# A change to a kernel

A Trainium2 kernel in Tile for eight cores. Each change is traced through the code before it is run; then its result is given, and at the end why.

## The inputs

From the reference program:

~~~python
D_MODEL = 1024
BATCH = 1
SEQ = 2048
DEPTH = 1
N_META = 16
SWA_HEADS = 8
SWA_KV_HEADS = 2
SWA_HEAD_DIM = 64
SWA_WIDTH = SWA_HEADS * SWA_HEAD_DIM
SWA_KV_WIDTH = SWA_KV_HEADS * SWA_HEAD_DIM
WINDOW = 128
GLA_HEADS = 4
GLA_WIDTH = D_MODEL - SWA_WIDTH
GLA_V_DIM = GLA_WIDTH // GLA_HEADS
GLA_K_DIM = GLA_V_DIM // 2
GLA_K_WIDTH = GLA_HEADS * GLA_K_DIM
GLA_GATE_RANK = 16
GLA_TAU = 16.0
GLA_CHUNK = 64
D_FF = ((8 * D_MODEL + 3 * 256 - 1) // (3 * 256)) * 256
LN_EPS = 1e-5
RMS_EPS = 1e-6
ALPHA = (2.0 * DEPTH) ** 0.25
BETA = (8.0 * DEPTH) ** -0.25
IN_SPLITS = (SWA_WIDTH, SWA_KV_WIDTH, SWA_KV_WIDTH,
             GLA_K_WIDTH, GLA_K_WIDTH, GLA_WIDTH,
             GLA_WIDTH, GLA_GATE_RANK)
D_IN = int(sum(IN_SPLITS))
NEG_INF = -1e30
kernel_name = "hymba_gla_swa_sink_alibi_deepnorm"
_drawn_inputs = setup_float32
def setup_float32(seed: int = 0) -> dict:
    key = jax.random.key(0)
    ks = jax.random.split(key, 20)
    f32 = jnp.float32
    nrm = lambda k, shape, s: jax.random.normal(k, shape, dtype=f32) * s
    col_scale = np.ones((D_IN,), dtype=np.float32)
    off = np.concatenate([[0], np.cumsum(IN_SPLITS)])
    col_scale[off[2]:off[3]] = BETA
    col_scale[off[5]:off[6]] = BETA
    return {
        "x": nrm(ks[0], (BATCH, SEQ, D_MODEL), 1.0),
        "meta_tokens": nrm(ks[1], (N_META, D_MODEL), 1.0),
        "ln_in_g": 1.0 + nrm(ks[2], (D_MODEL,), 0.02),
        "ln_in_b": nrm(ks[3], (D_MODEL,), 0.02),
        "w_in": nrm(ks[4], (DEPTH, D_MODEL, D_IN), D_MODEL ** -0.5) * jnp.asarray(col_scale),
        "b_in": nrm(ks[5], (DEPTH, D_IN), 0.02),
        "w_gate_lr2": nrm(ks[6], (DEPTH, GLA_GATE_RANK, GLA_K_WIDTH), GLA_GATE_RANK ** -0.5),
        "b_gate_lr2": nrm(ks[7], (DEPTH, GLA_K_WIDTH), 0.1),
        "attn_sinks": nrm(ks[8], (DEPTH, SWA_HEADS), 0.5),
        "gla_norm_g": 1.0 + nrm(ks[9], (DEPTH, GLA_V_DIM), 0.02),
        "w_out": nrm(ks[10], (DEPTH, D_MODEL, D_MODEL), BETA * D_MODEL ** -0.5),
        "ln1_g": 1.0 + nrm(ks[11], (DEPTH, D_MODEL), 0.02),
        "ln1_b": nrm(ks[12], (DEPTH, D_MODEL), 0.02),
        "w_ffn_gate": nrm(ks[13], (DEPTH, D_MODEL, D_FF), D_MODEL ** -0.5),
        "w_ffn_up": nrm(ks[14], (DEPTH, D_MODEL, D_FF), D_MODEL ** -0.5),
        "w_ffn_down": nrm(ks[15], (DEPTH, D_FF, D_MODEL), BETA * D_FF ** -0.5),
        "ln2_g": 1.0 + nrm(ks[16], (DEPTH, D_MODEL), 0.02),
        "ln2_b": nrm(ks[17], (DEPTH, D_MODEL), 0.02),
    }
def setup_float32(seed=0):
    import zlib
    import numpy as np
    out = dict(_drawn_inputs(seed))
    spreads = {}
    factors = {'meta_tokens': 3.889,
     'b_in': 4.463,
     'b_gate_lr2': 5.816,
     'attn_sinks': 8.0,
     'gla_norm_g': 8.0,
     'ln1_g': 2.723,
     'ln1_b': 2.767,
     'ln2_g': 2.86,
     'ln2_b': 2.874}
    for name, (base, spread) in spreads.items():
        noise = np.random.default_rng([zlib.crc32(name.encode()), seed]).standard_normal(out[name].shape)
        drawn = base * np.exp(spread * noise) if base else spread * noise
        out[name] = __import__('jax').numpy.asarray(drawn.astype(out[name].dtype))
    for name, factor in factors.items():
        out[name] = (out[name] * factor).astype(out[name].dtype)
    return out
def setup_inputs():
    return {k: jnp.asarray(v).astype(jnp.bfloat16) for k, v in setup_float32(0).items()}
~~~

## The kernel

This version passes the check below. Parts that the changes do not touch are left out, as marked.

~~~python
import numpy as np
import concourse.bass as bass
import concourse.tile as tile
from concourse import mybir
from concourse.libnrt import PhysicalAddress, get_dma_mask_from_physical, logical_to_physical_core_id
FP32 = mybir.dt.float32
BF16 = mybir.dt.bfloat16
AF = mybir.ActivationFunctionType
ALU = mybir.AluOpType
AX = mybir.AxisListType
ALPHA = 2.0 ** 0.25
LN_EPS = 1e-5
RMS_EPS = 1e-6
TAU = 16.0
GROUPS = [list(range(8))]
def input_shard_spec():
    return {}
def kernel(tc, ins, outs):
    nc = tc.nc
    out = outs[0]
    x = ins["x"]
    b_in = ins["b_in"]
# ... lines 23 to 30 left out
    with ExitStack() as st:
        const = st.enter_context(tc.sbuf_pool(name="const", bufs=1))
        wts = st.enter_context(tc.sbuf_pool(name="wts", bufs=1))
        ps = st.enter_context(tc.psum_pool(name="ps", bufs=1))
        SPLIT = 5
        aT0 = const.tile([128, SPLIT, 256], BF16, name="aT0")
        aTs = [aT0[:, f] for f in range(SPLIT)]
        sgp = st.enter_context(tc.sbuf_pool(name="sgp", bufs=3))
        ET = mybir.EngineType
        h1T = const.tile([128, 8, 256], BF16, name="h1T")
# ... lines 41 to 43 left out
        def mm_ps(name="mm"):
            return ps.tile([128, 512], FP32, name=name, tag="mm", bufs=6)
        def tp_ps(name="tp"):
            return ps.tile([128, 1024], BF16, name=name, tag="tp", bufs=2)
        ACTF = nc.scalar.activation
        man = ExitStack()
        man.enter_context(tc.manual_schedule(engines={ET.PE, ET.Activation, ET.DVE, ET.Pool, ET.SP}))
        every = act.tile([128, 8, 260], BF16, name="every")
        ccs = ExitStack()
        cc1 = ccs.enter_context(tc.collective(replica_groups=GROUPS, shared_outs=[every[:]], sems=1))
        warm = const.tile([128, 1], FP32, name="warm")
        nc.vector.memset(warm[:], 0.0)
        wz = const.tile([128, 512], BF16, name="wz")
        nc.vector.memset(wz[:], 0.0)
        ones = const.tile([1, 128], BF16, name="ones")
        nc.vector.memset(ones[:], 1.0)
        vra = const.tile([34, 128], BF16, name="vra")
        vrb = const.tile([32, 128], BF16, name="vrb")
        nc.vector.memset(vrb[:], 0.0)
        vrc = const.tile([17, 128], BF16, name="vrc")
        hT = act.tile([128, 8, 402], BF16, name="hT")
        nc.vector.memset(hT[:, :, 144:146], 0.0)
        neghalf = const.tile([128, 4], FP32, name="neghalf")
        nc.vector.memset(neghalf[:], -0.5)
        vs = act.tile([128, 3, 2, 65], BF16, name="vs")
        nc.vector.memset(vs[:], 1.0)
        ad = [act.tile([128, 2, 2, 128], BF16, name=f"ad{hh}") for hh in range(2)]
        sbd = act.tile([128, 2, 2, 128], BF16, name="sbd")
        nc.vector.memset(sbd[:], 0.0)
        nsl = const.tile([128, 8], FP32, name="nsl")
        for h in range(8):
            nc.vector.memset(nsl[:, h:h + 1], -(2.0 ** -(h + 1)))
        xo = act.tile([128, 2, 1024], BF16, name="xo")
        xm = act.tile([16, 1024], BF16, name="xm")
        xh = act.tile([128, 1024], BF16, name="xh")
        tab = const.tile([128, 16], FP32, name="tab")
        for arm in tc.SwitchCoreId([ET.SP], n=128):
# ... lines 81 to 85 left out
            nc.sync.dma_start(out=tab[:], in_=table_d[r:r + 1, :].to_broadcast([128, 16]))
        def rows(t, r0, n, src, eng=None):
            (eng or nc.scalar).dma_start(out=t[r0:r0 + n, :], in_=src.rearrange("(a p) -> a p", p=128))
        nc.sync.dma_start(out=xm[:], in_=ins["meta_tokens"][:, :])
# ... lines 90 to 92 left out
        ACTF(out=warm[:], in_=warm[:], func=AF.Softplus)
        ident = const.tile([128, 128], BF16, name="ident")
# ... lines 95 to 97 left out
        wg2 = const.tile([128, 256], BF16, name="wg2")
        nc.gpsimd.memset(wg2[:], 0.0)
        sk = const.tile([128, 8], BF16, name="sk")
# ... lines 101 to 106 left out
        wi = wts.tile([128, 8, 2336], BF16, name="wi", tag="wi")
        w_in_v = w_in[0].rearrange("(k p) e -> p k e", p=128)
        nc.gpsimd.memset(wi[:, :, 2320:2336], 0.0)
        def load_wi(a, b):
            nc.sync.dma_start(out=wi[:, :, a:b], in_=w_in_v[:, :, a:b])
# ... lines 112 to 117 left out
        bb = const.tile([128, 1152], BF16, name="bb")
# ... lines 119 to 125 left out
        wo = wts.tile([128, 8, 1024], BF16, name="wo")
        w_out = ins["w_out"][0]
        def load_wo():
            nc.sync.dma_start(out=wo[:], in_=w_out.rearrange("(k p) c -> p k c", p=128))
        wgu = []
        wgu_src = [ins[nm][0].rearrange("(k p) f -> p k f", p=128) for nm in ("w_ffn_gate", "w_ffn_up")]
        def load_gu(c, t):
            for gi in range(2):
                nc.sync.dma_start(out=t[:, gi, :, :], in_=wgu_src[gi][:, :, c * 256:(c + 1) * 256])
            wgu.append((t, 0))
            wgu.append((t, 1))
        def gu_tile(name="wgu"):
            return wts.tile([128, 2, 8, 256], BF16, name=name, tag="wgu", bufs=4)
        dist = const.tile([128, 2, 274], FP32, name="dist")
# ... lines 140 to 157 left out
        bias = const.tile([128, 2, 8, 274], FP32, name="bias")
        def bias_mul(h, eng):
            if eng == 0:
                nc.vector.tensor_scalar(out=bias[:, :, h, :], in0=dist[:], scalar1=-(2.0 ** -(h + 1)), scalar2=None, op0=ALU.mult)
            else:
                nc.scalar.mul(out=bias[:, :, h, :], in_=dist[:], mul=-(2.0 ** -(h + 1)))
        wps = mm_ps("wps")
        def warm_pe(n):
            for i in range(n):
                nc.tensor.matmul(wps[:], lhsT=wz[:, 0:128], rhs=wz[:], start=True, stop=True)
        warm_pe(12)
        V_LG, V_LB, V_Q, V_K, V_VS, V_QG, V_KG, V_VG, V_GL, V_BG, V_GN, V_1G, V_1B = 0, 8, 16, 20, 21, 22, 24, 26, 34, 35, 37, 38, 46
        vca = const.tile([128, 34], FP32, name="vca")
        vce = const.tile([128, 6], FP32, name="vce")
        vcg = const.tile([128, 2], FP32, name="vcg")
        vcb = const.tile([128, 20], FP32, name="vcb")
        def col(i, p0=0, p1=128, n=1):
            return vca[p0:p1, i:i + n] if i < 34 else vcb[p0:p1, i - 34:i - 34 + n]
        def pow_rs(rs, n=1):
            nc.gpsimd.tensor_tensor(out=rs, in0=rs, in1=neghalf[0:rs.shape[0], 0:n], op=ALU.pow)
        pts = [act.tile([128, 274, 8], BF16, name=f"pt{b}") for b in range(2)]
        junk_v = pts[1][:].rearrange("p k h -> p (k h)")[:, 0:1024]
        def sums_act(src, p):
            mv = wk.tile([128, 2], FP32, name="mva", tag="mva", bufs=3)
            ACTF(out=junk_v[0:p], in_=src, func=AF.Identity, scale=1.0 / 1024, accum_out=mv[0:p, 0:1])
            ACTF(out=junk_v[0:p], in_=src, func=AF.Square, scale=1.0 / 32, accum_out=mv[0:p, 1:2])
            return mv
        def sums_fin(mv, p, eps):
            sq = wk.tile([128, 1], FP32, name="sq", tag="sq", bufs=3)
            nc.vector.tensor_tensor(out=sq[0:p], in0=mv[0:p, 0:1], in1=mv[0:p, 0:1], op=ALU.mult)
            rs = wk.tile([128, 1], FP32, name="rsa", tag="rsa", bufs=3)
            nc.vector.scalar_tensor_tensor(out=rs[0:p], in0=mv[0:p, 1:2], scalar=eps, in1=sq[0:p], op0=ALU.add, op1=ALU.subtract)
            pow_rs(rs[0:p])
            return rs
        def ln_apply(src, p, mv, rs):
            nc.vector.tensor_scalar(out=src, in0=src, scalar1=mv[0:p, 0:1], scalar2=rs[0:p, :],
                                    op0=ALU.subtract, op1=ALU.mult)
        def evac_affine(eng, out_ap, in_ap, g_ap, b_ap):
            if eng == 0:
                nc.vector.tensor_scalar(out=out_ap, in0=in_ap, scalar1=g_ap, scalar2=b_ap,
                                        op0=ALU.mult, op1=ALU.add)
            else:
                ACTF(out=out_ap, in_=in_ap, func=AF.Identity, bias=b_ap, scale=g_ap)
        xs = [xo[:, t, :] for t in range(2)]
        mask8 = const.tile([128, 8], FP32, name="mask8")
        nc.vector.tensor_reduce(out=mask8[:], in_=ident[:].rearrange("p (k h) -> p h k", h=8), axis=AX.X, op=ALU.add)
        def stats(srcs, p):
            stt = wk.tile([128, 2, 6], FP32, name="stt", tag="stt", bufs=4)
            for jj in range(2):
                nc.vector.bn_stats(out=stt[0:p, jj, :], in_=srcs[jj])
            return stt
        def aggr(stt, p):
            mv = wk.tile([128, 2], FP32, name="mv", tag="mv", bufs=4)
            nc.vector.bn_aggr(out=mv[0:p, :], in_=stt[0:p].rearrange("p a b -> p (a b)"))
            return mv
        def rstd(mv, p):
            rs = wk.tile([128, 1], FP32, name="rs", tag="rs", bufs=4)
            nc.vector.tensor_scalar(out=rs[0:p], in0=mv[0:p, 1:2], scalar1=LN_EPS, scalar2=None, op0=ALU.add)
            pow_rs(rs[0:p])
            return rs
        def halves(t):
            return [t[:, 0:512], t[:, 512:1024]]
        st_m = wk.tile([128, 2, 6], FP32, name="stm", tag="stm")
# ... lines 221 to 226 left out
        vca_ps = ps.tile([128, 1024], BF16, name="vca_ps", tag="mm", bufs=6)
        nc.tensor.transpose(vca_ps[:, 0:34], vra[:], ident[0:34, 0:34])
        ln_apply(xs[0], 128, mv_0, rs_0)
        tpo_ = [[tp_ps("tp_own") if t == 0 else ps.tile([128, 1024], BF16, name="tp_ow1", tag="mm", bufs=6)
                 for _ in range(2)] for t in range(2)]
        def tpose_own(t):
            for k in (4, 5, 6, 7, 0, 1, 2, 3):
                nc.tensor.transpose(tpo_[t][k // 4][:, (k % 4) * 128:(k % 4 + 1) * 128], xs[t][:, k * 128:(k + 1) * 128], ident[:])
        KO = (4, 0, 5, 1, 6, 2, 7, 3)
        def evac_own(t, i0, i1):
            for k in KO[i0:i1]:
                evac_affine(k // 4, hT[:, k, 146 + t * 128:274 + t * 128], tpo_[t][k // 4][:, (k % 4) * 128:(k % 4 + 1) * 128],
                            col(V_LG + k), col(V_LB + k))
# ... lines 240 to 253 left out
        nslp = const.tile([128, 8], FP32, name="nslp")
        nc.gpsimd.tensor_scalar(out=nslp[:], in0=nsl[:], scalar1=tab[:, 0:1], scalar2=None, op0=ALU.mult)
        halo_m = const.tile([128, 1], FP32, name="halo_m")
        nc.gpsimd.tensor_scalar(out=halo_m[:], in0=tab[:, 1:2], scalar1=-1.0, scalar2=None, op0=ALU.mult)
        def bias_fix(h0, h1):
            nc.vector.tensor_scalar(out=bias[:, 0, h0:h1, 0:128], in0=bias[:, 0, h0:h1, 0:128],
                                    scalar1=halo_m[:], scalar2=None, op0=ALU.add)
            for blk in range(2):
                m0 = meta_o[blk]
                nc.gpsimd.tensor_tensor(out=bias[:, blk, h0:h1, m0:m0 + 16], in0=bias[:, blk, h0:h1, m0:m0 + 16],
                                        in1=nslp[:, h0:h1].unsqueeze(2).to_broadcast([128, h1 - h0, 16]), op=ALU.add)
                nc.gpsimd.tensor_copy(out=bias[:, blk, h0:h1, m0 + 16:m0 + 17], in_=sk[:, h0:h1].unsqueeze(2))
        def bias_pool(h):
            nc.gpsimd.tensor_scalar(out=bias[:, :, h, :], in0=dist[:], scalar1=-(2.0 ** -(h + 1)), scalar2=None, op0=ALU.mult)
# ... lines 268 to 281 left out
        def projT(cols, r0, r1, m=128):
            p = mm_ps()
            n = r1 - r0
            for k in KO:
                nc.tensor.matmul(p[0:m, 0:n], lhsT=wi[:, k, cols:cols + m], rhs=hT[:, k, r0:r1],
                                 start=(k == KO[0]), stop=(k == KO[7]))
            return p
        def own(tt):
            return slice(146 + tt * 128, 146 + (tt + 1) * 128)
        qT = act.tile([128, 4, 256], BF16, name="qT")
        def q_proj(t, eng):
            p = projT(t * 128, 146, 402)
            if eng == 0:
                nc.vector.tensor_scalar(out=qT[:, t, :], in0=p[:, 0:256], scalar1=col(V_Q + t), scalar2=0.125,
                                        op0=ALU.add, op1=ALU.mult)
            else:
                ACTF(out=qT[:, t, :], in_=p[:, 0:256], func=AF.Identity, scale=0.125, bias=vce[:, t:t + 1])
# ... lines 299 to 301 left out
        vcb_ps = ps.tile([128, 1024], BF16, name="vcb_ps", tag="mm", bufs=6)
# ... lines 303 to 306 left out
        kT = act.tile([128, 2, 402], BF16, name="kT")
        def k_proj(r0, r1):
            return projT(512, r0, r1)
        def k_evac(p, r0, r1):
            for g in range(2):
                gs, ot = slice(g * 64, (g + 1) * 64), slice((1 - g) * 64, (2 - g) * 64)
                ACTF(out=kT[gs, g, r0:r1], in_=p[gs, 0:r1 - r0], func=AF.Identity, bias=col(V_K, g * 64, (g + 1) * 64))
                nc.vector.tensor_copy(out=kT[ot, g, r0:r1], in_=kT[gs, g, r0:r1])
        def v_proj(i0, i1):
            p = mm_ps()
            for i in range(i0, i1):
                c0 = (0, 146, 274)[i]
                for k in KO:
                    nc.tensor.matmul(p[:, (i - i0) * 128:(i - i0 + 1) * 128], lhsT=hT[:, k, c0:c0 + 128], rhs=wi[:, k, 640:768],
                                     start=(k == KO[0]), stop=(k == KO[7]))
            return p
        def v_evac(p, i0, i1):
            n = i1 - i0
            nc.vector.tensor_tensor(out=vs[:, i0:i1, :, 0:64], in0=p[:, 0:n * 128].rearrange("p (i g d) -> p i g d", i=n, g=2),
                                    in1=bb[:, 0:128].rearrange("p (g d) -> p g d", g=2).unsqueeze(1).to_broadcast([128, n, 2, 64]), op=ALU.add)
# ... lines 327 to 339 left out
        for k in KO:
            evac_affine(k // 4, hT[:, k, 0:144], tpx[k // 4][:, k % 4, 0:144], col(V_LG + k), col(V_LB + k))
        qgT = act.tile([128, 2, 256], BF16, name="qgT")
        def qg_proj(ct, eng):
            p = projT(768 + ct * 128, 146, 402)
            if eng == 0:
                nc.vector.tensor_scalar(out=qgT[:, ct, :], in0=p[:, 0:256], scalar1=col(V_QG + ct), scalar2=0.125,
                                        op0=ALU.add, op1=ALU.mult)
            else:
                ACTF(out=qgT[:, ct, :], in_=p[:, 0:256], func=AF.Identity, scale=0.125, bias=vcg[:, ct:ct + 1])
        qg_proj(0, 1)
        qg_proj(1, 0)
        vcc_ps = ps.tile([128, 1024], BF16, name="vcc_ps", tag="mm", bufs=6)
        nc.tensor.transpose(vcc_ps[:, 0:17], vrc[:], ident[0:17, 0:17])
        nc.vector.tensor_copy(out=vcb[:, 3:20], in_=vcc_ps[:, 0:17])
        gnh = const.tile([128, 1], FP32, name="gnh")
        nc.vector.tensor_scalar(out=gnh[:], in0=col(V_GN), scalar1=0.5 / ALPHA, scalar2=None, op0=ALU.mult)
        nbg = act.tile([128, 2], FP32, name="nbg")
        nc.vector.tensor_scalar(out=nbg[:], in0=col(V_BG, n=2), scalar1=-1.0, scalar2=None, op0=ALU.mult)
        p = mm_ps()
        for i, k in enumerate(KO):
            q = i % 4
            nc.tensor.matmul(p[q * 32:(q + 1) * 32, 0:274], lhsT=wi[:, k, 2304:2336], rhs=hT[:, k, 128:402],
                             start=(i < 4), stop=(i >= 4), skip_group_check=True)
        glT = act.tile([128, 274], BF16, name="glT")
        nc.vector.tensor_scalar(out=glT[:], in0=p[:, 0:274], scalar1=col(V_GL), scalar2=None, op0=ALU.add)
        bias_fix(4, 8)
        kp = k_proj(0, 144)
        gps = []
        for ct in range(2):
            gp = mm_ps()
            nc.tensor.matmul(gp[:, 0:274], lhsT=wg2[:, ct * 128:(ct + 1) * 128], rhs=glT[:], start=True, stop=True)
            gps.append(gp)
        k_evac(kp, 0, 144)
        cs = act.tile([128, 2, 274], FP32, name="cs")
        for ct in range(2):
            sp = wk.tile([128, 274], FP32, name="sp", tag="sp")
            ACTF(out=sp[:], in_=gps[ct][:, 0:274], func=AF.Softplus, scale=-1.0, bias=nbg[:, ct:ct + 1])
            for a, b in ((18, 274), (0, 16)):
                nc.vector.tensor_tensor_scan(out=cs[:, ct, a:b], data0=sp[:, a:b], data1=sp[:, a:b], initial=0.0,
                                             op0=ALU.add, op1=ALU.bypass)
        kgT = act.tile([128, 2, 274], BF16, name="kgT")
        kps = [projT(1024 + ct * 128, 128, 402) for ct in range(2)]
        btot = act.tile([128, 2, 2], FP32, name="btot")
        b128 = act.tile([128, 2, 2], FP32, name="b128")
        nc.vector.tensor_scalar(out=btot[:, :, 0:1], in0=cs[:, :, 273:274], scalar1=-1.0 / TAU, scalar2=None, op0=ALU.mult)
        nc.vector.tensor_scalar(out=btot[:, :, 1:2], in0=cs[:, :, 15:16], scalar1=-1.0 / TAU, scalar2=None, op0=ALU.mult)
        for ct in range(2):
            nc.vector.tensor_scalar(out=kgT[:, ct, :], in0=kps[ct][:, 0:274], scalar1=col(V_KG + ct), scalar2=None, op0=ALU.add)
        vp = v_proj(0, 1)
        v_evac(vp, 0, 1)
        for par in range(2):
            nc.vector.tensor_scalar(out=b128[:, :, par:par + 1], in0=cs[:, :, 145:146], scalar1=(2 * par - 1) / TAU, scalar2=None, op0=ALU.mult)
        snd = act.tile([128, 260], BF16, name="snd")
        nc.gpsimd.tensor_copy(out=snd[:, 256:258].unsqueeze(2), in_=btot[:, :, 0:1])
        nc.gpsimd.tensor_tensor(out=snd[:, 258:260].unsqueeze(2), in0=btot[:, :, 0:1], in1=snd[:, 256:258].unsqueeze(2), op=ALU.subtract)
        dms = []
        for ct in range(2):
            b = cs[:, ct, 18:274]
            bc = b.rearrange("p (c t) -> p c t", c=4)
            rf = wk.tile([128, 4, 1], FP32, name="rf", tag="rf")
            nc.gpsimd.tensor_tensor(out=rf[:], in0=bc[:, :, 0:1], in1=bc[:, :, 63:64], op=ALU.add)
            nc.gpsimd.tensor_scalar(out=rf[:], in0=rf[:], scalar1=0.5, scalar2=None, op0=ALU.mult)
            dm = wk.tile([128, 4, 64], FP32, name="dm", tag="dm")
            nc.gpsimd.tensor_tensor(out=dm[:], in0=bc, in1=rf[:].to_broadcast([128, 4, 64]), op=ALU.subtract)
            d1 = wk.tile([128, 2, 2, 64], FP32, name="d1", tag="d1")
# ... lines 406 to 408 left out
        oT = act.tile([128, 8, 256], BF16, name="oT")
        vbd = act.tile([128, 8, 65], BF16, name="vbd")
        def score(blk, h):
            kc = (0, 128)[blk]
            jq, par, g = h // 2, h % 2, h // 4
            sp_ = mm_ps("sc")
            nc.tensor.matmul(sp_[:, 0:274], lhsT=qT[par * 64:(par + 1) * 64, jq, blk * 128:(blk + 1) * 128],
                             rhs=kT[par * 64:(par + 1) * 64, g, kc:kc + 274], start=True, stop=True)
            s_ = wk.tile([128, 274], FP32, name="s", tag="s", bufs=3)
            nm = wk.tile([128, 1], FP32, name="nm", tag="nm", bufs=4)
            nc.vector.tensor_tensor_reduce(out=s_[:], in0=sp_[:, 0:274], in1=bias[:, blk, h, :], scale=-1.0, scalar=3e38,
                                           op0=ALU.add, op1=ALU.min, accum_out=nm[:])
            ACTF(out=pts[blk][:, :, h], in_=s_[:], func=AF.Exp, scale=-1.0, bias=nm[:])
        def scores(blk, g):
            for h in range(4 * g, 4 * g + 4):
                score(blk, h)
        at = {}
        def at_m(blk):
            m0 = meta_o[blk]
            tpm = at[blk, "tm"] = tp_ps("tpm")
            nc.tensor.transpose(tpm[:, 0:128], pts[blk][:, m0:m0 + 16, :].rearrange("p k h -> p (k h)"), ident[:])
        def at_me(blk):
            ptm = wk.tile([128, 128], BF16, name="ptm", tag="ptm")
            (nc.scalar.copy if blk else nc.vector.tensor_copy)(out=ptm[:], in_=at[blk, "tm"][:, 0:128])
            at[blk, "m"] = ptm
            at[blk, "o"] = wk.tile([128, 512], BF16, name="osb", tag="osb")
        def chunks(blk):
            return (((0, 128), 0), ((146, 274), 1)) if blk == 0 else (((18, 146), 1), ((146, 274), 2))
        def at_t(blk, g):
            P = pts[blk]
            tpa = at[blk, g, "t"] = tp_ps("tpa")
            for ci, ((c0, c1), _) in enumerate(chunks(blk)):
                for t in range(4):
                    nc.tensor.transpose(tpa[:, ci * 512 + t * 128:ci * 512 + (t + 1) * 128], P[:, c0:c1, g * 4 + t], ident[:])
        def at_te(blk, g, eng):
            pta = wk.tile([128, 2, 512], BF16, name="pta", tag="pta", bufs=2)
            (nc.vector.tensor_copy if eng == 0 else nc.scalar.copy)(out=pta[:].rearrange("p a b -> p (a b)"), in_=at[blk, g, "t"][:])
            at[blk, g] = pta
        def at_v(blk):
            for g in range(2):
                pta, ptm = at[blk, g], at[blk, "m"]
                o_ps = at[blk, g, "o"] = mm_ps("o_ps")
                for t in range(4):
                    for ci in range(2):
                        nc.tensor.matmul(o_ps[:, t * 65:(t + 1) * 65], lhsT=pta[:, ci, t * 128:(t + 1) * 128],
                                         rhs=vs[:, chunks(blk)[ci][1], g, :], start=(t == 0 and ci == 0), stop=False, skip_group_check=True)
                nc.tensor.matmul(o_ps[:, 0:260], lhsT=ptm[:], rhs=vbd[:, g * 4:(g + 1) * 4, :].rearrange("p h d -> p (h d)"),
                                 start=False, stop=True, skip_group_check=True)
        def at_n(blk):
            osb, P, m0 = at[blk, "o"], pts[blk], meta_o[blk]
            ov = [at[blk, g, "o"][:, 0:260].rearrange("p (t d) -> p t d", t=4) for g in range(2)]
            den = [wk.tile([128, 4, 1], FP32, name="den", tag="den") for g in range(2)]
            for g in range(2):
                nc.vector.tensor_tensor(out=den[g][:], in0=ov[g][:, :, 64:65], in1=P[:, m0 + 16, g * 4:(g + 1) * 4].unsqueeze(2), op=ALU.add)
            for g in range(2):
                nc.vector.reciprocal(out=den[g][:], in_=den[g][:])
            for g in range(2):
                nc.vector.tensor_tensor(out=osb[:, g * 256:(g + 1) * 256].rearrange("p (t d) -> p t d", t=4), in0=ov[g][:, :, 0:64],
                                        in1=den[g][:].to_broadcast([128, 4, 64]), op=ALU.mult)
        def at_o(blk):
            osb = at[blk, "o"]
            tpo = tp_ps("tpo")
            for t in range(4):
                nc.tensor.transpose(tpo[:, t * 128:(t + 1) * 128], osb[:, t * 128:(t + 1) * 128], ident[:])
            ACTF(out=oT[:, 0:4, blk * 128:(blk + 1) * 128], in_=tpo[:, 0:512].rearrange("p (t q) -> p t q", t=4),
                 func=AF.Copy, scale=1.0 / ALPHA)
        ks = act.tile([128, 2, 274], BF16, name="ks")
        es = []
        for ct in range(2):
            e = wk.tile([128, 274], BF16, name="es", tag="es")
# ... lines 479 to 481 left out
        for ct in range(2):
# ... lines 483 to 486 left out
        vg = act.tile([128, 2, 512], BF16, name="vg")
        def vg_proj(tt):
            p = mm_ps()
            for k in KO:
                nc.tensor.matmul(p[:], lhsT=hT[:, k, own(tt)], rhs=wi[:, k, 1280:1792], start=(k == KO[0]), stop=(k == KO[7]))
            nc.vector.tensor_tensor(out=vg[:, tt, :], in0=p[:], in1=bb[:, 128:640], op=ALU.add)
        vg_proj(0)
        kst = act.tile([128, 2, 256], BF16, name="kst")
        kstm = act.tile([16, 256], BF16, name="kstm")
        qi = act.tile([128, 2, 256], BF16, name="qi")
        qm = act.tile([128, 2, 256], BF16, name="qm")
        km = act.tile([128, 2, 256], BF16, name="km")
        x1 = act.tile([128, 2, 256], BF16, name="x1")
        x2 = act.tile([128, 2, 256], BF16, name="x2")
        dec = {}
        def decays_act(ct):
# ... lines 503 to 506 left out
            e1, e2, e3, e4, e = dec[ct] = [wk.tile([128, 256], BF16, name=f"e{i}", tag=f"e{i}") for i in range(5)]
# ... lines 508 to 516 left out
        def decays_mul(ct, eng):
            kk = kgT[:, ct, 18:274]
            e1, e2, e3, e4, e = dec[ct]
            eng.tensor_tensor(out=qm[:, ct, :], in0=qgT[:, ct, :], in1=e1[:], op=ALU.mult)
            eng.tensor_tensor(out=km[:, ct, :], in0=kk, in1=e2[:], op=ALU.mult)
            for par, src in ((0, kk), (1, qgT[:, ct, :])):
                v = lambda a: a.rearrange("p (h c t) -> p h c t", h=2, c=2)[:, :, par, :]
                eng.tensor_tensor(out=v(x1[:, ct, :]), in0=v(src), in1=v(e3[:]), op=ALU.mult)
        def decays_x2(ct, eng):
            kk = kgT[:, ct, 18:274]
            e4 = dec[ct][3]
            eng.tensor_tensor(out=x2[:, ct, 0:128], in0=kk[:, 0:128], in1=e4[:, 0:128], op=ALU.mult)
            eng.tensor_tensor(out=x2[:, ct, 128:256], in0=qgT[:, ct, 128:256], in1=e4[:, 128:256], op=ALU.mult)
        def decays_qi(ct):
            nc.gpsimd.tensor_tensor(out=qi[:, ct, :], in0=qgT[:, ct, :], in1=dec[ct][4][:], op=ALU.mult)
# ... lines 532 to 541 left out
        for ct in range(2):
# ... lines 543 to 549 left out
        def hres(tt):
            for half in range(2):
                hc = slice(half * 512, (half + 1) * 512)
                nc.gpsimd.tensor_tensor(out=hx, in0=xo[:, tt, hc], in1=gbr[0][:, hc], op=ALU.mult)
                nc.gpsimd.tensor_tensor(out=xo[:, tt, hc], in0=hx, in1=gbr[1][:, hc], op=ALU.add)
# ... lines 555 to 562 left out
        def s_mm(tt):
            for ct in range(2):
                for hh in range(2):
                    h = 2 * ct + hh
                    nc.tensor.matmul(s_ps[hh * 64:(hh + 1) * 64, ct * 128:(ct + 1) * 128],
                                     lhsT=kst[:, tt, ct * 128 + hh * 64:ct * 128 + (hh + 1) * 64],
                                     rhs=vg[:, tt, h * 128:(h + 1) * 128], start=(tt == 0 and ct == 0), stop=(tt == 1), skip_group_check=True)
        vm_p = mm_ps()
        def vm_mm(jr):
            for jx in jr:
                cols = (640, 1280, 1408, 1536, 1664)[jx]
                for k in KO:
                    nc.tensor.matmul(vm_p[:, jx * 16:(jx + 1) * 16], lhsT=wi[:, k, cols:cols + 128], rhs=hT[:, k, 128:144],
                                     start=(k == KO[0]), stop=(k == KO[7]))
# ... lines 577 to 587 left out
        wgm = wts.tile([128, 4, 2, 8, 256], BF16, name="wgm", tag="wi")
# ... lines 589 to 592 left out
        vmT = act.tile([128, 4, 16], BF16, name="vmT")
        vrT = act.tile([128, 16, 8], BF16, name="vrT")
# ... lines 595 to 602 left out
        rg = act.tile([128, 2, 512], BF16, name="rg")
        rgp = {}
        def rg_mm(tt, kr=range(8)):
            if tt not in rgp:
                rgp[tt] = mm_ps()
            p = rgp[tt]
            if tt == 1:
                nc.tensor.matmul(p[:], lhsT=ones[:], rhs=bb[0:1, 640:1152], start=True, stop=False)
            for k in [KO[q] for q in kr]:
                nc.tensor.matmul(p[:], lhsT=hT[:, k, own(tt)], rhs=wi[:, k, 1792:2304], start=(k == KO[0] and tt == 0), stop=(k == KO[7]))
        def rg_ev(tt):
            if tt == 0:
                nc.vector.tensor_tensor(out=rg[:, tt, :], in0=rgp[tt][:], in1=bb[:, 640:1152], op=ALU.add)
            else:
                nc.scalar.copy(out=rg[:, tt, :], in_=rgp[tt][:])
        at_t(0, 0)
        at_te(0, 0, 1)
        rg_mm(0, range(0, 3))
        decays_x2(1, nc.gpsimd)
        for ct in range(2):
            decays_qi(ct)
        vgm = act.tile([16, 512], BF16, name="vgm")
# ... lines 625 to 629 left out
        nc.gpsimd.tensor_copy(out=vbd[:, :, 64:65], in_=mask8[:].unsqueeze(2))
        a2 = []
        smeta = act.tile([128, 256], BF16, name="smeta")
        def smeta_f():
            sm_ps = mm_ps("sm_ps")
            for ct in range(2):
                for hh in range(2):
                    h = 2 * ct + hh
                    nc.tensor.matmul(sm_ps[hh * 64:(hh + 1) * 64, ct * 128:(ct + 1) * 128],
                                     lhsT=kstm[:, ct * 128 + hh * 64:ct * 128 + (hh + 1) * 64],
                                     rhs=vgm[:, h * 128:(h + 1) * 128], start=True, stop=True)
            nc.scalar.copy(out=smeta[:], in_=sm_ps[:, 0:256])
        def intra(hh):
            hs = slice(hh * 64, (hh + 1) * 64)
            p = mm_ps()
            pv = p[:].rearrange("p (tt ct i) -> p tt ct i", tt=2, ct=2)
            for tt in range(2):
                o = tt * 128
                for ct in range(2):
                    nc.tensor.matmul(pv[0:64, tt, ct, 0:64], lhsT=km[hs, ct, o:o + 64], rhs=qm[hs, ct, o:o + 64], start=True, stop=True)
                    nc.tensor.matmul(pv[64:128, tt, ct, 0:64], lhsT=wz[hs, 0:64], rhs=wz[hs, 0:64], start=True, stop=True)
                    nc.tensor.matmul(pv[64:128, tt, ct, 64:128], lhsT=km[hs, ct, o + 64:o + 128], rhs=qm[hs, ct, o + 64:o + 128], start=True, stop=True)
                    nc.tensor.matmul(pv[0:64, tt, ct, 64:128], lhsT=x1[hs, ct, o:o + 64], rhs=x1[hs, ct, o + 64:o + 128], start=True, stop=True)
            a = ad[hh]
            pf = p[:].rearrange("p (s i) -> p s i", s=4)
            af = a[:].rearrange("p tt ct i -> p (tt ct) i")
            cp = nc.vector.tensor_copy if hh == 0 else nc.scalar.copy
            cp(out=af, in_=pf)
            nc.gpsimd.affine_select(out=af, in_=af, compare_op=ALU.is_ge, fill=0.0, base=0,
                                    pattern=[[0, 4], [1, 128]], channel_multiplier=-1)
        def cross(hh):
            hs = slice(hh * 64, (hh + 1) * 64)
            p = mm_ps()
            for ct in range(2):
                nc.tensor.matmul(p[:, ct * 128:(ct + 1) * 128], lhsT=x2[hs, ct, 0:128], rhs=x2[hs, ct, 128:256], start=True, stop=True)
            a = act.tile([128, 2, 128], BF16, name=f"a2{hh}")
            nc.scalar.copy(out=a[:].rearrange("p c i -> p (c i)"), in_=p[:, 0:256])
            a2.append(a)
        bm = act.tile([128, 2, 8], FP32, name="bm")
        wgt = act.tile([128, 2, 9], FP32, name="wgt")
        def prefix():
            for ct in range(2):
                nc.vector.tensor_tensor(out=bm[:, ct, :], in0=every[:, :, 256 + ct], in1=every[:, :, 258 + ct], op=ALU.add)
            nc.vector.tensor_tensor(out=bm[:], in0=bm[:], in1=tab[:, 2:10].unsqueeze(1).to_broadcast([128, 2, 8]), op=ALU.mult)
            pcs = []
            for ct in range(2):
                pc = wk.tile([128, 8], FP32, name="pc", tag="pc")
                nc.vector.tensor_tensor_scan(out=pc[:], data0=bm[:, ct, :], data1=bm[:, ct, :], initial=0.0, op0=ALU.add, op1=ALU.bypass)
                ACTF(out=wgt[:, ct, 0:8], in_=pc[:], func=AF.Exp, scale=-1.0, bias=pc[:, 7:8])
                ACTF(out=wgt[:, ct, 8:9], in_=pc[:, 7:8], func=AF.Exp)
        def prefix_b():
            for ct in range(2):
# ... lines 682 to 684 left out
            RR = (0, 1, 2, 3, 4, 5, 6, 8)
            for r in RR:
                for ct in range(2):
# ... lines 688 to 690 left out
                    else:
                        dg = wk.tile([128, 128], BF16, name="dg", tag="dg", bufs=8)[:]
                    dgs[ct, r] = dg
                    if ct == 0 or r < 2:
                        nc.vector.tensor_scalar(out=dg, in0=ident[:], scalar1=wgt[:, ct, r:r + 1], scalar2=None, op0=ALU.mult)
                    else:
                        ACTF(out=dg, in_=ident[:], func=AF.Copy, scale=wgt[:, ct, r:r + 1])
                    src = every[:, r, ct * 128:(ct + 1) * 128] if r < 8 else smeta[:, ct * 128:(ct + 1) * 128]
                    nc.tensor.matmul(si_ps[:, ct * 128:(ct + 1) * 128], lhsT=dg, rhs=src,
                                     start=(r == 0 and ct == 0), stop=(r == 8), skip_group_check=True)
            return si_ps
        def prefix_c(si_ps):
            for hh in range(2):
                hs = slice(hh * 64, (hh + 1) * 64)
                nc.scalar.copy(out=sbd[hs, :, hh, :], in_=si_ps[hs, 0:256].rearrange("p (c d) -> p c d", c=2))
        sr = act.tile([128, 2, 512], BF16, name="sr")
        th = h1T[:, 0:4, :].rearrange("p (t a) c -> p t (a c)", t=2)
        def silu_r(tt):
            ACTF(out=th[:, tt, :], in_=rg[:, tt, :], func=AF.Tanh, scale=0.5)
            nc.gpsimd.tensor_tensor(out=th[:, tt, :], in0=th[:, tt, :], in1=rg[:, tt, :], op=ALU.mult)
        def silu_add(tt):
            nc.gpsimd.tensor_tensor(out=sr[:, tt, :], in0=th[:, tt, :], in1=rg[:, tt, :], op=ALU.add)
        ops = {}
        def op_k(tt, kr, halves=(0, 1)):
            for half in halves:
                if (tt, half) not in ops:
                    ops[tt, half] = [mm_ps("op"), 0]
                for k in kr:
                    p, n = ops[tt, half]
                    nc.tensor.matmul(p[:], lhsT=oT[:, k, tt * 128:(tt + 1) * 128], rhs=wo[:, k, half * 512:(half + 1) * 512],
                                     start=(n == 0), stop=(n == 7), skip_group_check=True)
                    ops[tt, half][1] = n + 1
        ogs = {}
        def og_mm(tt):
            o_ps = ogs[tt] = mm_ps("og_ps")
            for ct in range(2):
                for hh in range(2):
                    h = 2 * ct + hh
                    oh = o_ps[:, h * 128:(h + 1) * 128]
                    nc.tensor.matmul(oh, lhsT=ad[hh][:, tt, ct, :], rhs=vg[:, tt, h * 128:(h + 1) * 128],
                                     start=(h == 0), stop=False, skip_group_check=True)
                    if tt == 1:
                        nc.tensor.matmul(oh, lhsT=a2[hh][:, ct, :], rhs=vg[:, 0, h * 128:(h + 1) * 128],
                                         start=False, stop=False, skip_group_check=True)
            for ct in range(2):
                nc.tensor.matmul(o_ps[:, ct * 256:(ct + 1) * 256], lhsT=qi[:, ct, tt * 128:(tt + 1) * 128],
                                 rhs=sbd[:, ct].rearrange("p h d -> p (h d)"), start=False, stop=True, skip_group_check=True)
        def og_norm(tt):
            o_ps = ogs[tt]
            p0f = pts[0][:].rearrange("p k h -> p (k h)")
            rs4 = wk.tile([128, 4], FP32, name="rs4", tag="rs4")
            for h in range(4):
                ACTF(out=p0f[:, 1600 + h * 128:1728 + h * 128], in_=o_ps[:, h * 128:(h + 1) * 128], func=AF.Square,
                     scale=128.0 ** -0.5, accum_out=rs4[:, h:h + 1])
            nc.gpsimd.tensor_scalar(out=rs4[:], in0=rs4[:], scalar1=RMS_EPS, scalar2=None, op0=ALU.add)
            pow_rs(rs4[:], 4)
            ogs[tt, 1] = rs4
        def og_gate(tt):
            o_ps, rs4 = ogs[tt], ogs[tt, 1]
            p0f = pts[0][:].rearrange("p k h -> p (k h)")
            og = p0f[:, tt * 512:(tt + 1) * 512]
            for h in range(4):
                hs = slice(h * 128, (h + 1) * 128)
                nc.vector.scalar_tensor_tensor(out=og[:, hs], in0=o_ps[:, hs], scalar=rs4[:, h:h + 1], in1=sr[:, tt, hs],
                                               op0=ALU.mult, op1=ALU.mult)
            ogs[tt] = og
        def og_t(tt):
            og = ogs[tt]
            tp = tp_ps("tp_og")
            for h in range(4):
                nc.tensor.transpose(tp[:, h * 128:(h + 1) * 128], og[:, h * 128:(h + 1) * 128], ident[:])
            ACTF(out=oT[:, 4:8, tt * 128:(tt + 1) * 128], in_=tp[:, 0:512].rearrange("p (h q) -> p h q", h=4),
                 func=AF.Copy, scale=gnh[:])
        xns = {}
        lac = {}
        sbuf_s = bias[:].rearrange("p b h k -> p (b h k)")
        def sview(tt, half):
            return sbuf_s[:, tt * 1024 + half * 512:tt * 1024 + (half + 1) * 512]
        def op_add(tt, half):
            if half == 0:
                lac[tt] = wk.tile([128, 4], FP32, name="lac", tag="lac")
            acc = lac[tt]
            sv = sview(tt, half)
            nc.vector.tensor_tensor_reduce(out=sv, in0=ops[tt, half][0][:], in1=xo[:, tt, half * 512:(half + 1) * 512], scale=1.0,
                                           scalar=0.0, op0=ALU.add, op1=ALU.add, accum_out=acc[:, half:half + 1])
            ACTF(out=pts[0][:].rearrange("p k h -> p (k h)")[:, 1600:2112], in_=sv, func=AF.Square, scale=1.0 / 32,
                 accum_out=acc[:, 2 + half:3 + half])
        def ln1_a(tt):
            acc = lac[tt]
            m = wk.tile([128, 4], FP32, name="m", tag="m")
            nc.vector.tensor_scalar(out=m[:, 0:1], in0=acc[:, 0:1], scalar1=acc[:, 1:2], scalar2=1.0 / 1024, op0=ALU.add, op1=ALU.mult)
            nc.vector.tensor_scalar(out=m[:, 1:2], in0=acc[:, 0:1], scalar1=acc[:, 1:2], scalar2=-1.0 / 1024, op0=ALU.add, op1=ALU.mult)
            nc.vector.scalar_tensor_tensor(out=m[:, 2:3], in0=m[:, 0:1], scalar=m[:, 1:2], in1=acc[:, 2:3], op0=ALU.mult, op1=ALU.add)
            rs = wk.tile([128, 1], FP32, name="rs", tag="rs", bufs=4)
            nc.vector.tensor_scalar(out=rs[:], in0=acc[:, 3:4], scalar1=m[:, 2:3], scalar2=LN_EPS / ALPHA ** 2, op0=ALU.add, op1=ALU.add)
            pow_rs(rs[:])
            xn = xo[:, tt, :]
            nmr = wk.tile([128, 1], FP32, name="nmr", tag="nmr")
            nc.vector.tensor_tensor(out=nmr[:], in0=m[:, 1:2], in1=rs[:], op=ALU.mult)
            nc.vector.tensor_scalar(out=xn[:, 0:512], in0=sview(tt, 0), scalar1=m[:, 0:1], scalar2=rs[:],
                                    op0=ALU.subtract, op1=ALU.mult)
            ACTF(out=xn[:, 512:1024], in_=sview(tt, 1), func=AF.Identity, bias=nmr[:], scale=rs[:])
        tph = {}
        def ln1_t(tt):
            xn = xo[:, tt, :]
            tps = tph[tt] = [tp_ps("tp_h1") for _ in range(2)]
            for k in range(8):
                nc.tensor.transpose(tps[k // 4][:, (k % 4) * 128:(k % 4 + 1) * 128], xn[:, k * 128:(k + 1) * 128], ident[:])
        def ln1_e(tt):
            tps = tph[tt]
            for k in KO:
                evac_affine(k // 4, h1T[:, k, tt * 128:(tt + 1) * 128], tps[k // 4][:, (k % 4) * 128:(k % 4 + 1) * 128],
                            col(V_1G + k), col(V_1B + k))
        def gate_up(f, c0, c1):
            t, jf = wgu[f]
            n = c1 - c0
            if f == 2 and c0 == 0:
                pg, pu = [ps.tile([128, 512], FP32, name="pgt", tag="tp", bufs=2) for _ in range(2)]
            else:
                pg = mm_ps("pg")
                pu = mm_ps("pu")
            order = [(gi, k) for k in KO for gi in range(2)] if f == 0 else [(gi, k) for gi in range(2) for k in KO]
            for gi, k in order:
                nc.tensor.matmul((pg, pu)[gi][:, 0:n], lhsT=t[:, gi, k, jf * 128:(jf + 1) * 128], rhs=h1T[:, k, c0:c1],
                                 start=(k == KO[0]), stop=(k == KO[7]))
            sg = sgp.tile([128, 256], BF16, name="sg", tag="sg", bufs=3)
            ACTF(out=sg[:, 0:n], in_=pg[:, 0:n], func=AF.Silu)
            nc.vector.scalar_tensor_tensor(out=aTs[f][:, c0:c1], in0=pu[:, 0:n], scalar=1.0 / ALPHA, in1=sg[:, 0:n],
                                           op0=ALU.mult, op1=ALU.mult)
        for hh in range(2):
            intra(hh)
        hres(1)
        for hh in range(2):
            cross(hh)
        nc.scalar.copy(out=vgm[:], in_=tp_vm[0:16, 0:512])
        prefix()
        scores(1, 1)
        nc.vector.tensor_tensor(out=vbd[:, :, 0:64].rearrange("p (g t) d -> p g t d", g=2),
                                in0=tp_vm[:, 512:640].rearrange("p (g d) -> p g d", g=2).unsqueeze(2).to_broadcast([128, 2, 4, 64]),
                                in1=mask8[:].rearrange("p (g t) -> p g t", g=2).unsqueeze(3).to_broadcast([128, 2, 4, 64]), op=ALU.mult)
        rg_mm(0, range(3, 8))
        rg_ev(0)
        smeta_f()
        silu_r(0)
        silu_add(0)
        at_t(0, 1)
        rg_mm(1)
        at_m(1)
        si_ps = prefix_b()
# ... lines 840 to 850 left out
        at_t(1, 1)
        at_te(1, 1, 0)
        og_mm(1)
        at_o(0)
        nc.vector.tensor_tensor(out=sr[:, 1, :], in0=th[:, 1, :], in1=rg[:, 1, :], op=ALU.add)
        og_norm(1)
        ACTF(out=warm[:], in_=warm[:], func=AF.Silu)
        at_v(1)
        op_k(0, range(4), (0,))
        og_gate(0)
        at_n(1)
        op_k(0, range(2), (1,))
        og_t(0)
        op_k(0, range(2, 4), (1,))
        at_o(1)
        og_gate(1)
        op_k(0, range(4, 8), (0,))
        og_t(1)
        op_add(0, 0)
        op_k(0, range(4, 8), (1,))
        op_add(0, 1)
        op_k(1, range(4))
        ln1_a(0)
        op_k(1, range(4, 8), (0,))
        ln1_t(0)
        op_k(1, range(4, 8), (1,))
        ln1_e(0)
        op_add(1, 0)
        op_add(1, 1)
        ln1_a(1)
        for f in range(SPLIT):
            gate_up(f, 0, 128)
# ... lines 883 to 888 left out
        xs = const.tile([128, 3, 512], BF16, name="xs")
# ... lines 890 to 897 left out
        wd = act.tile([128, 22, 1024], BF16, name="wd")
# ... lines 899 to 902 left out
        aT = act.tile([128, 22 - SPLIT, 256], BF16, name="aT")
# ... lines 904 to 906 left out
        gb1 = act.tile([128, 2, 512], BF16, name="gb1")
        xg = act.tile([128, 3, 512], FP32, name="xg")
# ... lines 909 to 913 left out
        PIECES = ((0, 64, 2), (64, 64, 2), (128, 64, 2), (192, 32, 4), (224, 32, 4))
        pair, gb = {}, {}
        for sp in (2, 4):
            n, w = 128 // sp, 1024 // sp
            for nm in ("ln2_g", "ln2_b"):
                t = gb[sp, nm] = act.tile([128, w], BF16, name=f"{nm}{sp}")
                for q in range(sp):
                    nc.sync.dma_start(out=t[q * n:(q + 1) * n, :], in_=ins[nm][0:1, q * w:(q + 1) * w].to_broadcast([n, w]))
            if sp == 4:
                t = pair[sp] = act.tile([128, 128], FP32, name=f"pair{sp}")
# ... lines 924 to 929 left out
        evb = wts.tile([128, 16384], BF16, name="evs", tag="wi")
# ... lines 931 to 935 left out
        with tc.manual_schedule(engines={ET.PE, ET.Activation, ET.DVE, ET.Pool, ET.SP}), \
# ... lines 937 to 951 left out
            def ln2_stats(pc):
# ... lines 953 to 955 left out
                if sp == 2:
                    xr[pc] = wk.tile([128, 512], FP32, name="xr", tag="xr")[:]
                    nc.vector.tensor_tensor(out=xr[pc], in0=x, in1=xs[:, pc, :], op=ALU.add)
                    x = xr[pc]
                else:
                    xr[pc] = x
                    mv = sts[pc] = wk.tile([128, 2], FP32, name="mv", tag="mv")
                    sq = wk.tile([128, 256], BF16, name="sq", tag="sq")
# ... lines 964 to 966 left out
                stt = wk.tile([128, 6], FP32, name="st6", tag="st6")
                nc.vector.bn_stats(out=stt[:], in_=x)
                mv = sts[pc] = wk.tile([128, 2], FP32, name="mv", tag="mv")
                nc.vector.bn_aggr(out=mv[:], in_=stt[:])
                nc.vector.scalar_tensor_tensor(out=mv[:, 1:2], in0=mv[:, 0:1], scalar=mv[:, 0:1], in1=mv[:, 1:2], op0=ALU.mult, op1=ALU.add)
                if sp == 2:
                    sw = wk.tile([128, 2], FP32, name="sw", tag="sw")
# ... lines 974 to 976 left out
            def ln2(pc):
# ... lines 978 to 980 left out
                rs = wk.tile([128, 1], FP32, name="rs", tag="rs")
# ... lines 982 to 988 left out
                yn = wk.tile([128, 512], BF16, name="yn", tag="yn")
# ... lines 990 to 1031 left out
~~~

## The check

Each version is built for the chip and then run in the instruction-level simulator with its race detector on. The run must end, and the outputs must be finite and agree with the reference within bounds. A version can fail by a data race, a semaphore race, a deadlock, NaN or inf, wrong values, a read of memory that it has not written, or a refusal by the build. The simulator fills memory that was never written with NaN and refuses most reads of bytes that still belong to an earlier tile. Tile gives a tile its slot at its first write; tiles of one tag take their slots in the order in which the code first writes them, while other ready work may be reordered; a deadlock over slots is found when the kernel is built.

## Change 1, to the kernel above

~~~diff
--- before.py
+++ after.py
@@ -351,11 +351,6 @@
         qg_proj(1, 0)
         vcc_ps = ps.tile([128, 1024], BF16, name="vcc_ps", tag="mm", bufs=6)
         nc.tensor.transpose(vcc_ps[:, 0:17], vrc[:], ident[0:17, 0:17])
-        nc.vector.tensor_copy(out=vcb[:, 3:20], in_=vcc_ps[:, 0:17])
-        gnh = const.tile([128, 1], FP32, name="gnh")
-        nc.vector.tensor_scalar(out=gnh[:], in0=col(V_GN), scalar1=0.5 / ALPHA, scalar2=None, op0=ALU.mult)
-        nbg = act.tile([128, 2], FP32, name="nbg")
-        nc.vector.tensor_scalar(out=nbg[:], in0=col(V_BG, n=2), scalar1=-1.0, scalar2=None, op0=ALU.mult)
         p = mm_ps()
         for i, k in enumerate(KO):
             q = i % 4
@@ -363,6 +358,11 @@
                              start=(i < 4), stop=(i >= 4), skip_group_check=True)
         glT = act.tile([128, 274], BF16, name="glT")
         nc.vector.tensor_scalar(out=glT[:], in0=p[:, 0:274], scalar1=col(V_GL), scalar2=None, op0=ALU.add)
+        nc.vector.tensor_copy(out=vcb[:, 3:20], in_=vcc_ps[:, 0:17])
+        gnh = const.tile([128, 1], FP32, name="gnh")
+        nc.vector.tensor_scalar(out=gnh[:], in0=col(V_GN), scalar1=0.5 / ALPHA, scalar2=None, op0=ALU.mult)
+        nbg = act.tile([128, 2], FP32, name="nbg")
+        nc.vector.tensor_scalar(out=nbg[:], in0=col(V_BG, n=2), scalar1=-1.0, scalar2=None, op0=ALU.mult)
         bias_fix(4, 8)
         kp = k_proj(0, 144)
         gps = []
@@ -657,14 +657,16 @@
             cp(out=af, in_=pf)
             nc.gpsimd.affine_select(out=af, in_=af, compare_op=ALU.is_ge, fill=0.0, base=0,
                                     pattern=[[0, 4], [1, 128]], channel_multiplier=-1)
-        def cross(hh):
-            hs = slice(hh * 64, (hh + 1) * 64)
+        def cross():
             p = mm_ps()
-            for ct in range(2):
-                nc.tensor.matmul(p[:, ct * 128:(ct + 1) * 128], lhsT=x2[hs, ct, 0:128], rhs=x2[hs, ct, 128:256], start=True, stop=True)
-            a = act.tile([128, 2, 128], BF16, name=f"a2{hh}")
-            nc.scalar.copy(out=a[:].rearrange("p c i -> p (c i)"), in_=p[:, 0:256])
-            a2.append(a)
+            for hh in range(2):
+                hs = slice(hh * 64, (hh + 1) * 64)
+                for ct in range(2):
+                    nc.tensor.matmul(p[:, hh * 256 + ct * 128:hh * 256 + (ct + 1) * 128], lhsT=x2[hs, ct, 0:128], rhs=x2[hs, ct, 128:256],
+                                     start=True, stop=True)
+            a = act.tile([128, 2, 2, 128], BF16, name="a2")
+            nc.scalar.copy(out=a[:].rearrange("p h c i -> p (h c i)"), in_=p[:])
+            a2.extend([a[:, 0], a[:, 1]])
         bm = act.tile([128, 2, 8], FP32, name="bm")
         wgt = act.tile([128, 2, 9], FP32, name="wgt")
         def prefix():
@@ -730,7 +732,7 @@
                     nc.tensor.matmul(oh, lhsT=ad[hh][:, tt, ct, :], rhs=vg[:, tt, h * 128:(h + 1) * 128],
                                      start=(h == 0), stop=False, skip_group_check=True)
                     if tt == 1:
-                        nc.tensor.matmul(oh, lhsT=a2[hh][:, ct, :], rhs=vg[:, 0, h * 128:(h + 1) * 128],
+                        nc.tensor.matmul(oh, lhsT=a2[hh][:, ct], rhs=vg[:, 0, h * 128:(h + 1) * 128],
                                          start=False, stop=False, skip_group_check=True)
             for ct in range(2):
                 nc.tensor.matmul(o_ps[:, ct * 256:(ct + 1) * 256], lhsT=qi[:, ct, tt * 128:(tt + 1) * 128],
@@ -804,7 +806,7 @@
         def gate_up(f, c0, c1):
             t, jf = wgu[f]
             n = c1 - c0
-            if f == 2 and c0 == 0:
+            if f == 1 and c0 == 0:
                 pg, pu = [ps.tile([128, 512], FP32, name="pgt", tag="tp", bufs=2) for _ in range(2)]
             else:
                 pg = mm_ps("pg")
@@ -820,15 +822,18 @@
         for hh in range(2):
             intra(hh)
         hres(1)
-        for hh in range(2):
-            cross(hh)
+        cross()
         nc.scalar.copy(out=vgm[:], in_=tp_vm[0:16, 0:512])
         prefix()
-        scores(1, 1)
+        score(1, 4)
+        score(1, 5)
+        rg_mm(0, range(3, 5))
+        score(1, 6)
+        score(1, 7)
         nc.vector.tensor_tensor(out=vbd[:, :, 0:64].rearrange("p (g t) d -> p g t d", g=2),
                                 in0=tp_vm[:, 512:640].rearrange("p (g d) -> p g d", g=2).unsqueeze(2).to_broadcast([128, 2, 4, 64]),
                                 in1=mask8[:].rearrange("p (g t) -> p g t", g=2).unsqueeze(3).to_broadcast([128, 2, 4, 64]), op=ALU.mult)
-        rg_mm(0, range(3, 8))
+        rg_mm(0, range(5, 8))
         rg_ev(0)
         smeta_f()
         silu_r(0)
@@ -854,15 +859,15 @@
         at_o(0)
         nc.vector.tensor_tensor(out=sr[:, 1, :], in0=th[:, 1, :], in1=rg[:, 1, :], op=ALU.add)
         og_norm(1)
-        ACTF(out=warm[:], in_=warm[:], func=AF.Silu)
         at_v(1)
         op_k(0, range(4), (0,))
         og_gate(0)
         at_n(1)
-        op_k(0, range(2), (1,))
+        op_k(0, range(1), (1,))
         og_t(0)
-        op_k(0, range(2, 4), (1,))
+        op_k(0, range(1, 4), (1,))
         at_o(1)
+        ACTF(out=warm[:], in_=warm[:], func=AF.Silu)
         og_gate(1)
         op_k(0, range(4, 8), (0,))
         og_t(1)
@@ -872,8 +877,9 @@
         op_k(1, range(4))
         ln1_a(0)
         op_k(1, range(4, 8), (0,))
+        op_k(1, range(4, 5), (1,))
         ln1_t(0)
-        op_k(1, range(4, 8), (1,))
+        op_k(1, range(5, 8), (1,))
         ln1_e(0)
         op_add(1, 0)
         op_add(1, 1)
~~~

### Trace

1. The hunks, in order.
 - Hunk a: `vcb[:, 3:20]`, `gnh` and `nbg` move below the gate matmuls and `glT`, so `vcc_ps` (tag "mm", 6 buffers) is drained later.
 - Hunk b: `cross()` puts four products into one `mm_ps` tile; a single `a2` tile [128,2,2,128] replaces two.
 - Hunk c: `og_mm` indexes `a2[hh][:, ct]`.
 - Hunk d: the "tp" pair in `gate_up` goes to f == 1 instead of f == 2.
 - Hunk e: `cross()` is called once; `scores(1, 1)` is opened into four `score` calls with `rg_mm(0, range(3, 5))` in the middle, and `range(5, 8)` follows.
 - Hunk f: the Silu warm-up moves after `at_o(1)`; the `op_k(0, ..., (1,))` split is 1+3 instead of 2+2.
 - Hunk g: `op_k(1, range(4, 5), (1,))` moves ahead of `ln1_t(0)`.

2. Hunk a: does `glT` now read a column not yet written? `col(V_GL)` has V_GL = 34, hence `vcb[:, 0:1]`. The moved copy writes columns 3 to 19, which hold V_GN (37) and above. `nbg` reads V_BG = 35 with n=2, hence columns 1 and 2. Columns 0 to 2 are filled elsewhere, near `vcb_ps` (partly left out), ahead of both positions. `gnh` reads column 3 right after the moved copy, and Tile orders that read after that write. `nbg` is still traced before the Softplus that uses it as bias.

3. Hunk a, slots: after `vcc_ps` the "mm" tiles are p, kp, gp0, gp1, kps0, kps1. The sixth after it is kps1, whose first write may need the `vcc_ps` slot. The drain sits on VectorE behind `glT`, which needs p and the `vcb[:, 0:1]` filled earlier, and p's matmuls are issued on PE before kp. No cycle runs through kps1.

4. Hunk b, shapes: p is [128,512] FP32, 2048 bytes, one bank. Columns for (hh, ct) = (0,0), (0,1), (1,0), (1,1) are 0:128, 128:256, 256:384, 384:512. Every product has start=True. Each start clears the bits of the whole bank but no data, and nothing accumulates afterwards, so finished columns survive. The copy of `p[:]` reads 512 columns, all written. SBUF size is unchanged: 2 × 512 bytes became 1024.

5. Hunk b, array position: which rows of the PE array does each product use? The operands are `x2[hs, ct, 0:128]` and `x2[hs, ct, 128:256]` with `hs = slice(hh * 64, (hh + 1) * 64)`. For hh=0 the contraction sits on partitions 0 to 63; for hh=1 on 64 to 127. These are two disjoint row tiles of one 64-row mode. Each output covers all 128 PSUM partitions, so all four quadrants of the bank.

6. Are two such writes kept apart? Issue order is (0,0), (0,1) on the low rows, then (1,0), (1,1) on the high rows. Between (0,1) and (1,0) no instruction intervenes, and the high-row weights target a row group that does not conflict. The Trainium skill's page on TensorE states that matmuls at different row groups run concurrently, about 4 ns apart in start. A 128-column stream lasts over 50 ns even warm, so (1,0) streams while (0,1) still writes.

7. Does something else order them? Columns 128:256 and 256:384 are disjoint, so there is no data dependency, and both are PE instructions, which get only queue order from Tile. Completion in program order does not close this: the two writes overlap in time before either finishes. The Trainium skill's PSUM page says different row tiles may not access the same bank at the same time, that software must prevent it, and that two such TensorE writes into one bank × quadrant raise the collision error at four or more fp32 columns. Here there are 128 columns in the same four quadrants.

8. Was the old form exposed? Old `cross(0)` and `cross(1)` each took their own `mm_ps`, so each row tile had its own bank. `intra(hh)` likewise has one tile per hh, and even its zero fill uses `wz[hs, 0:64]` on the same rows. The block-diagonal `sbd` lets `og_mm` contract all 128 rows. The merged `cross` is the place where disjoint row tiles share a bank; the line `p = mm_ps()` above the hh loop is the fault.

9. Hunk c: the entries are APs `a[:, 0]` and `a[:, 1]` of shape [128,2,128]; `[:, ct]` gives [128,128], the same stationary shape as before. `og_mm(1)` is called after `cross()`, with the copy between. Legal.

10. Hunk d: the two `pgt` tiles at f=1 take the slots of the `tp_h1` pair, read by `ln1_e(0)` on VectorE and ScalarE. Those reads are traced before the `gate_up` loop, so they never wait on f=1. The f=1 Silu and multiply then free both slots. f=2 returns to "mm", where the tiles of f=0 and the drained `ops` leave room.

11. Hunk e: `rgp[0]` exists from `rg_mm(0, range(0, 3))`. Indices 0-2, 3-4, 5-7 cover KO once, with start only at KO[0] and stop at KO[7]. The scores in between write their own banks. The new pair waits on nothing that later scores produce.

12. Hunks f and g: `ops[0, 1]` counts 1, 4, 8 and `ops[1, 1]` counts 4, 5, 8, so stop falls on n == 7. `ops[1, 1]` was created by `op_k(1, range(4))`, so no new slot is asked for. Index 4 reads `oT[:, 4, 128:256]`, written by `og_t(1)` earlier. `warm` is read and written by ScalarE alone here.

13. Lines of `prefix_b` and `decays_act` are left out, and nothing above rests on them. Everything except steps 5 to 8 closes. The forecast is a PSUM bank conflict in the merged `cross`: low-row and high-row matmuls writing one bank and the same quadrants with only queue order between them. It does not depend on scheduling, since PE order is fixed and the two are adjacent. The remaining doubt is whether the check models concurrency between row tiles; if not, the values are right and the version would pass.

Verdict before the run: it fails with a data race (chance of passing: 30 in 100).

### Result

The version failed with a data race.

~~~text
concourse.bass_interp.WorkerRaceCondition: Worker process crashed during simulation: 6 (exit code 1), 8 (exit code 1)
Worker 6 raised bass_rust.PsumBankConflict: PSUM bank conflict (core 5): PE WRITE(mm_1397) and the earlier PE WRITE(mm_1397) both use PSUM bank 0, partitions 0-31, and nothing orders them: the earlier instruction is PE instruction #600 and engine PE is only synchronized with PE instructions through #500. PSUM collision: two Tensor Engine matmuls from different row tiles (stationary operands at SBUF partitions 0 and 64, tiling mode 64x128) write the same PSUM bank quadrant (partitions 0-127 and 0-127) without ordering. The PE array runs different row tiles of one tiling mode concurrently; on tr [cut]
Prior Instruction I-1399 :  PE Matmult wait:S[Pool_88]>=58 out=[dt.float32@mm_1397_set+128:[[512, 128], [1, 128]]] in=[dt.bfloat16@x2_1112_set+384:[[512, 64], [1, 128]], dt.bfloat16@x2_1112_set+256:[[512, 64], [1, 128]]] start_tensor_calc=True stop_tensor_calc=True tile_size=(64, 128) tile_position=(0, 0) ldweights=False  layer=timed_kernel
Current Instruction I-1400 :  PE Matmult out=[dt.float32@mm_1397_set+256:[[512, 128], [1, 128]]] in=[dt.bfloat16@x2_1112_set+32896:[[512, 64], [1, 128]], dt.bfloat16@x2_1112_set+32768:[[512, 64], [1, 128]]] start_tensor_calc=True stop_tensor_calc=True tile_size=(64, 128) tile_position=(64, 0) ldweights=False  layer=timed_kernel
Prior Instruction Traceback:
File "kernel.py", line 825, in kernel
cross()
File "kernel.py", line 665, in cross
nc.tensor.matmul(p[:, hh * 256 + ct * 128:hh * 256 + (ct + 1) * 128], lhsT=x2[hs, ct, 0:128], rhs=x2[hs, ct, 128:256],
~~~

## Trying a fix

Steps 5 to 7 found this: I-1399 (columns 128, stationary partition 0) and I-1400 (columns 256, stationary partition 64) are `(0,1)` and `(1,0)` of `cross`, both into mm_1397. Each row tile needs its own bank; the single `a2` tile can stay.

~~~diff
--- before.py
+++ after.py
@@ -659,12 +659,12 @@
                                     pattern=[[0, 4], [1, 128]], channel_multiplier=-1)
         def cross():
-            p = mm_ps()
+            a = act.tile([128, 2, 2, 128], BF16, name="a2")
             for hh in range(2):
                 hs = slice(hh * 64, (hh + 1) * 64)
+                p = mm_ps()
                 for ct in range(2):
-                    nc.tensor.matmul(p[:, hh * 256 + ct * 128:hh * 256 + (ct + 1) * 128], lhsT=x2[hs, ct, 0:128], rhs=x2[hs, ct, 128:256],
+                    nc.tensor.matmul(p[:, ct * 128:(ct + 1) * 128], lhsT=x2[hs, ct, 0:128], rhs=x2[hs, ct, 128:256],
                                      start=True, stop=True)
-            a = act.tile([128, 2, 2, 128], BF16, name="a2")
-            nc.scalar.copy(out=a[:].rearrange("p h c i -> p (h c i)"), in_=p[:])
+                nc.scalar.copy(out=a[:, hh].rearrange("p c i -> p (c i)"), in_=p[:, 0:256])
             a2.extend([a[:, 0], a[:, 1]])
         bm = act.tile([128, 2, 8], FP32, name="bm")
~~~

Each `hh` now writes its own live "mm" tile, so the two row tiles never share a bank. Slot use in `cross` returns to two tiles, each drained by its own ScalarE copy, as in the passing kernel, and SBUF size is unchanged. What remains is a second fault behind the first, in the moved `vcb` copy, the f == 1 "tp" pair or left-out lines; the trace found none, so passing is likely. Chance of passing: 88 in 100.

The patched version passed the check.

The pass confirms that one PSUM tile per row group clears the conflict and that no second fault showed; the patched version was not run on a chip. The patch cures the fault: it separates the banks and adds no wait between the row groups. It gives up the merged PSUM tile and the single ScalarE copy, and keeps the one `a2` tile and the other hunks. Those hunks were tested together, so none is proven alone.

## Why change 1 failed

The Trainium skill's PSUM page decides the case: different row tiles may not write one bank at the same time, and software must order them. Before the change each `cross(hh)` call took its own `p = mm_ps()`, and two live tiles never share a bank, so each row tile had its own. A chip would be harmed: that page reports error 1004 for such writes at four or more fp32 columns per matmul, and here there are 128.

The trace in hindsight. The forecast before the first run was right about the fault, and steps 5 to 7 decided it. A recount of step 12's counts, 1, 4, 8 and 4, 5, 8, confirms them. The result settles step 13's doubt: the check does model concurrent row tiles. The patched version keeps hunks a, c, d, e, f and g as they were, and its pass supports steps 2, 3 and 9 to 12. Step 2's statement about columns 0 to 2 leaned on left-out lines.

To carry over. When a change merges several matmul outputs into one PSUM tile, check the start partitions of the stationary operands: products from different row tiles of one tiling mode that nothing but queue order separates must not write the same bank in the same quadrants, even when their output columns are disjoint. Give each row tile its own PSUM tile, or make the later row tile's matmul wait until the earlier one's write has completed.
